# A change to a kernel

A Trainium2 kernel in Tile. Each change is traced through the code before it is run; then its result is given, and at the end why.

## The inputs

From the reference program:

~~~python
D_MODEL = 1024
BATCH = 1
SEQ = 128
DEPTH = 2
DEC_BATCH = 1
DEC_SEQ = 512
PAST_LEN = 128
GRID_W = 64
MIX_W = D_MODEL // 2
N_BRANCH = 3
A_HEADS = 4
A_HEAD_DIM = MIX_W // (2 * A_HEADS)
ROPE_THETA = 10000.0
Q_BLOCK = 128
B_HEADS = 4
B_VDIM = MIX_W // B_HEADS
B_KDIM = B_VDIM // 2
GLA_RANK = 16
GLA_TAU = 16.0
GLA_CHUNK = 32
S5_W = MIX_W
S5_GROUP = 16
S5_G = S5_W // S5_GROUP
S5_P = 64
FFN_DIM = -(-8 * D_MODEL // (3 * 256)) * 256
EPS = 1e-6
IN_WIDTHS = (MIX_W, MIX_W, MIX_W, B_HEADS * B_KDIM, B_HEADS * B_KDIM, MIX_W, MIX_W, 2 * GLA_RANK, S5_W, N_BRANCH * D_MODEL)
IN_DIM = sum(IN_WIDTHS)
kernel_name = "hybrid_diffattn_gla_s5_dit_step"
~~~

The reference program's inputs, by name, type and shape:

~~~text
x_prompt: float32 [1, 128, 1024]
x_sample: float32 [1, 512, 1024]
cache_diff_k: float32 [1, 2, 128, 4, 2, 64]
cache_diff_v: float32 [1, 2, 128, 4, 128]
state_gla: float32 [1, 2, 2, 4, 64, 128]
state_s5: float32 [1, 2, 2, 2, 32, 64]
c: float32 [1, 1024]
c_ctx: float32 [1024]
w_mod: float32 [2, 1024, 6144]
b_mod: float32 [2, 6144]
norm1_g: float32 [2, 1024]
norm2_g: float32 [2, 1024]
w_in: float32 [2, 1024, 6688]
diff_qn_g: float32 [2, 64]
diff_kn_g: float32 [2, 64]
diff_lam: float32 [2, 4, 64]
diff_subln_g: float32 [2, 128]
gla_wa2: float32 [2, 2, 16, 256]
gla_ba: float32 [2, 2, 256]
gla_on_g: float32 [2, 128]
s5_lam_re: float32 [2, 2, 32, 64]
s5_lam_im: float32 [2, 2, 32, 64]
s5_log_dt: float32 [2, 2, 32]
s5_b_re: float32 [2, 2, 32, 64, 16]
s5_b_im: float32 [2, 2, 32, 64, 16]
s5_c_re: float32 [2, 2, 32, 16, 64]
s5_c_im: float32 [2, 2, 32, 16, 64]
s5_d: float32 [2, 512]
s5_w_glu: float32 [2, 512, 1024]
s5_b_glu: float32 [2, 1024]
w_branch: float32 [2, 3, 512, 1024]
w_out: float32 [2, 1024, 1024]
w_ffn_gate: float32 [2, 1024, 2816]
w_ffn_up: float32 [2, 1024, 2816]
w_ffn_down: float32 [2, 2816, 1024]
~~~

## The kernel

This version passes the check below. Parts that the changes do not touch are left out, as marked.

~~~python
import math
from contextlib import ExitStack
import numpy as np
import concourse.bass as bass
import concourse.tile as tile
from concourse import mybir
from concourse._compat import with_exitstack
F32 = mybir.dt.float32
F32R = mybir.dt.float32r
U8 = mybir.dt.uint8
I32 = mybir.dt.int32
AF = mybir.ActivationFunctionType
ALU = mybir.AluOpType
AX = mybir.AxisListType
PSUM = bass.MemoryType.PSUM
DRAM = bass.MemoryType.DRAM
P = 128
L = 2
D = 1024
NP = 128
NS = 512
T = NP + NS
HT = T // 2
# ... lines 24 to 27 left out
SP_ = 82
RV = 1024 + 8 * SP_
RW = RV + 1280
# ... lines 31 to 37 left out
def tile_hybrid(ctx: ExitStack, tc: tile.TileContext, i: dict, o: dict):
    nc = tc.nc
    act, dve, pool, pe, sync = nc.scalar, nc.vector, nc.gpsimd, nc.tensor, nc.sync
    cp = ctx.enter_context(tc.tile_pool(name="cp", bufs=1))
    big = ctx.enter_context(tc.tile_pool(name="big", bufs=1))
    wp = ctx.enter_context(tc.tile_pool(name="wp", bufs=2))
    psd = ctx.enter_context(tc.tile_pool(name="psd", bufs=2, space=PSUM))
    psm = ctx.enter_context(tc.tile_pool(name="psm", bufs=2, space=PSUM))
    dr = ctx.enter_context(tc.tile_pool(name="dr", bufs=1, space=DRAM))
    pss = ctx.enter_context(tc.tile_pool(name="pss", bufs=1, space=PSUM))
    def ps_m(name):
        return psm.tile([P, 2, 512], F32, tag="m", name=name)
    def ps_t(name):
        return pss.tile([P, 2, 512], F32, tag="t", name=name)
    def flat(ps):
        return ps.rearrange("p a b -> p (a b)")
    def hs(hf):
        return slice(hf * HT, (hf + 1) * HT)
    def load(pool_, ap, name, dt=F32, tag=None, bufs=None):
# ... lines 57 to 64 left out
    x = big.tile([P, DC, T], F32, tag="xm", name="x0")
    sync.dma_start(x, i["xT"])
    vec = load(cp, i["vec"], "vec")
    ident = load(cp, i["ident"], "ident")
# ... lines 69 to 73 left out
    rope = cp.tile([P, 2, NS], F32, name="rope")
    def V(l, name, j=0, n=1):
        b = VEC[name][0] + j
        return vec[:, l, b:b + n]
# ... lines 78 to 95 left out
                    wt = (mp or wp).tile([P, 4, 256], F32, tag="raw", name=f"wm{l}_{r}_{kc}", bufs=8 if mp else 3)
# ... lines 97 to 126 left out
    def wload(ap, n, pool_=None):
        k = cnt[0]
        cnt[0] += 1
        raw = wp.tile([P, 1024], F32, tag="raw", name=f"raw{k}", bufs=3)
        sync.dma_start(raw[:, :n], ap)
        hi = (pool_ or wp).tile([P, 1024], F32R, tag="whi", name=f"whi{k}")
# ... lines 133 to 135 left out
    def dense_half(w, off, kcs, xh, xl, hf):
# ... lines 137 to 139 left out
        ps = psd.tile([P, 512], F32, tag="d", name=f"pd{k}")
        last = len(kcs) - 1
        for n, kc in enumerate(kcs):
            wh = hi[:, off + n * P:off + (n + 1) * P]
            wl = lo[:, off + n * P:off + (n + 1) * P]
            for j, (ww, xx) in enumerate(((wh, xh), (wh, xl), (wl, xh))):
                pe.matmul(ps[:, :HT], ww, xx[hf][:, kc, :], start=(n == 0 and j == 0), stop=(n == last and j == 2))
        return ps[:, :HT]
# ... lines 148 to 153 left out
        dense_mm(wload(ap, 1024), 0, list(range(8)), xh, xl, fn)
    def dense_group(pool_, items, xh, xl, pre, mid):
        ws = [wload(ap, 1024, pool_ if n < len(items) - 2 else None) for n, (ap, fn) in enumerate(items)]
        pre()
        for hf in range(2):
            for w, (ap, fn) in zip(ws, items):
                fn(hf, dense_half(w, 0, list(range(8)), xh, xl, hf))
            if hf == 0:
                mid()
# ... lines 163 to 169 stand in the diff
        k = n * nm
        v, y, t1 = (sm[0:w, j, 0:k] for j in range(3))
        dve.tensor_scalar_add(v, pc[0:w, 0:k], EPS)
        dve.tensor_scalar(y.bitcast(I32), v.bitcast(I32), -0.5, RSEED, op0=ALU.mult, op1=ALU.add)
        for _ in range(3):
# ... lines 175 to 180 stand in the diff
            else:
                for m in range(2):
                    pe.matmul(out[m * 64:m * 64 + 64, t * w:(t + 1) * w],
                              y[:, t * 2 + m:t * 2 + m + 1].to_broadcast([w, 64]), ident[0:w, 0:w],
                              start=True, stop=True, tile_position=(0, m * 64))
    def pair(name):
        return [[big.tile([P, DC, HT], F32R, tag=f"h{w}{hf}", name=f"h{w}{hf}{name}") for hf in range(2)] for w in "hl"]
    class Norm:
        def __init__(self, x, a, sh, name):
            self.x, self.a, self.sh, self.name = x, a, sh, name
            self.st = ExitStack()
            self.tp = self.st.enter_context(tc.tile_pool(name=f"n{name}", bufs=1, reuse_waits="tile", side="right"))
# ... lines 193 to 195 left out
        def stats(self, hf):
            x, tp, name = self.x, self.tp, self.name
            acc = tp.tile([P, HT], F32, tag="nacc", name=f"nacc{name}{hf}", bufs=2)
            for c in range(DC):
                if c == 0:
                    act.square(acc, x[:, c, hs(hf)])
                else:
                    sq = tp.tile([P, HT], F32, tag="nt", name=f"nsq{name}{c}{hf}", bufs=self.nb)
# ... lines 204 to 208 left out
        def apply(self, hf):
            a, sh, tp, name = self.a, self.sh, self.tp, self.name
            hh, hl = self.h[0][hf], self.h[1][hf]
# ... lines 212 to 234 left out
    def s5_tables(l, tb, tabs):
        R_d = dr.tile([8, P, RW], F32, name=f"R_d{l}")
        Z_d = dr.tile([32, 32, 240], F32, name=f"Z_d{l}")
# ... lines 238 to 243 left out
        def sm(name, n=32):
            return tb.tile([P, n], F32, tag="s_" + name, name=f"{name}_{l}", bufs=1)
# ... lines 246 to 286 left out
        for _ in range(3):
# ... lines 288 to 295 left out
        def double(X, k, n=None):
# ... lines 297 to 299 left out
        def powers(name, n, r, i_):
            X = tb.tile([P, 2, 32, n], F32, tag=name, name=f"{name}_{l}", bufs=1)
            pool.memset(X[:, 0, :, 0:1], 1.0)
            pool.memset(X[:, 1, :, 0:1], 0.0)
            dve.tensor_copy(X[:, 0, :, 1], r)
            dve.tensor_copy(X[:, 1, :, 1], i_)
            double(X, 1)
            double(X, 2)
            double(X, 4, min(4, n - 5))
            return X
# ... lines 310 to 312 left out
        E64 = tb.tile([P, 2, 32], F32, tag="E64", name=f"E64_{l}", bufs=1)
        cmul(E64[:, 0], E64[:, 1], E8[:, 0, :, 7], E8[:, 1, :, 7], E8[:, 0, :, 1], E8[:, 1, :, 1], tt[:, :, 0], dve, dve)
        PP = tb.tile([P, 2, 32, 10], F32, tag="PP", name=f"PP_{l}", bufs=1)
        pool.memset(PP, 0.0)
        PW = tb.tile([P, 2, 32, 8], F32, tag="PW", name=f"PW_{l}", bufs=1)
        for ri in range(2):
            act.copy(PP[0:64, ri, :, 0:9], PA[0:64, ri])
            act.copy(PP[64:P, ri, :, 1:10], PA[64:P, ri, :, ::-1])
            act.copy(PW[0:64, ri], PA[0:64, ri, :, 7::-1])
            act.copy(PW[64:P, ri], PA[64:P, ri, :, 0:8])
        yield
        for e in range(8):
            gs = slice(e * 4, e * 4 + 4)
            R = tb.tile([P, RW], F32, tag="R", name=f"R{l}_{e}", bufs=2)
            Wt = R[:, 0:1024]
            PH = R[:, 1024:RV].rearrange("p (a b c) -> p a b c", a=2, b=4)
            Vc = R[:, RV:].rearrange("p (g r x o) -> p g r x o", g=4, r=2, o=16)
            tp_ = tb.tile([P, 4, 8, 8], F32, tag="Z", name=f"tp{l}_{e}", bufs=1)
            for rows, w0, w1 in ((slice(0, 64), 17, 0), (slice(64, P), 0, 65)):
                def o64(j):
                    return PH[rows, j, :, w0:w0 + 64].rearrange("p g (a b) -> p g a b", a=8)
                def e1(j):
                    return E1[rows, j, gs, 0:8].unsqueeze(2).to_broadcast([64, 4, 8, 8])
                def e8(j):
                    return E8[rows, j, gs].unsqueeze(3).to_broadcast([64, 4, 8, 8])
                cmul(o64(0), o64(1), e8(0), e8(1), e1(0), e1(1), tp_[rows], dve, dve)
                for j in range(2):
                    act.copy(PH[rows, j, :, w0 + 64:w0 + 65], E64[rows, j, gs].unsqueeze(2))
                    act.copy(PH[rows, j, :, w1:w1 + 17], PH[rows, j, :, w0:w0 + 17])
            bcr = bc8[:, e]
            FBt = tb.tile([P, 2, 4, 32], F32, tag="FB", name=f"FB{l}_{e}", bufs=2)
            pool.memset(FBt[:, :, :, 16:32], 0.0)
            FB = FBt[:, :, :, 0:16]
            tm = tb.tile([P, 4, 10, 16], F32, tag="tm", name=f"tm{l}_{e}", bufs=2)
            tf = tm[:, :, 0, :]
            def fb(j):
                return f[:, j * 32 + e * 4:j * 32 + e * 4 + 4].unsqueeze(2).to_broadcast([P, 4, 16])
            cmul(FB[:, 0], FB[:, 1], bcr[:, 0], bcr[:, 1], fb(0), fb(1), tf, dve, dve)
            Wc = tb.tile([P, 4, 2, 8, 16], F32, tag="Wc", name=f"Wc{l}_{e}", bufs=2)
            def pw(t, n):
                return t.unsqueeze(3).to_broadcast([P, 4, n, 16])
            def mid(t, n):
                return t.unsqueeze(2).to_broadcast([P, 4, n, 16])
            cmul(Wc[:, :, 0], Wc[:, :, 1], pw(PW[:, 0, gs], 8), pw(PW[:, 1, gs], 8),
                 mid(FB[:, 0], 8), mid(FB[:, 1], 8), tm[:, :, 0:8], pool, pool)
            cr, ci = mid(bcr[:, 2], 10), mid(bcr[:, 3], 10)
            tv = tb.tile([P, 4, 10, 16], F32, tag="tm", name=f"tv{l}_{e}", bufs=2)
            dve.tensor_mul(Vc[:, :, 0], cr, pw(PP[:, 0, gs], 10))
            dve.tensor_mul(tv, ci, pw(PP[:, 1, gs], 10))
            dve.tensor_sub(Vc[:, :, 0], Vc[:, :, 0], tv)
            dve.tensor_mul(Vc[:, :, 1], cr, pw(PP[:, 1, gs], 10))
            dve.tensor_mul(tv, ci, pw(PP[:, 0, gs], 10))
            v1 = Vc[:, :, 1].rearrange("p g x o -> p g (x o)")
            dve.scalar_tensor_tensor(v1, v1, -1.0, tv.rearrange("p g x o -> p g (x o)"), op0=ALU.mult, op1=ALU.subtract)
            pt = ps_m(f"pwt{l}_{e}")
            for g in range(4):
                for ri in range(2):
                    pe.transpose(pt[:, g // 2, ((g % 2) * 2 + ri) * P:((g % 2) * 2 + ri + 1) * P],
                                 Wc[:, g, ri].rearrange("p s i -> p (s i)"), ident)
            act.copy(Wt, pt.rearrange("p a b -> p (a b)"))
            pool.dma_start(R_d[e], R)
            pk = ps_m(f"pk{l}_{e}")
            for ri in range(2):
                for g in range(4):
                    for d, rows, at in ((0, slice(0, 64), 0), (1, slice(64, P), 2)):
                        pe.matmul(pk[32 * g:32 * g + 32, d, 0:P], FBt[rows, ri, g, :],
                                  Vc[rows, g, ri, at:at + 8, :].rearrange("p x o -> p (x o)"),
                                  start=(ri == 0), stop=(ri == 1), tile_position=(64 * d, 32 * g))
            Z = tb.tile([P, 240], F32, tag="Z", name=f"Z{l}_{e}", bufs=1)
            act.copy(Z[:, 0:128], pk[:, 1, 0:128])
            act.copy(Z[:, 128:240], pk[:, 0, 16:128])
            dve.tensor_add(Z[:, 112:128], Z[:, 112:128], pk[:, 0, 0:16])
            pool.dma_start(Z_d[gs].rearrange("g i c -> (g i) c"), Z)
            yield
        for s in range(8):
            pool.dma_start(M_d[s * 16:(s + 1) * 16], Z_d[:, 0:16, (7 - s) * 16:(7 - s) * 16 + P].rearrange("g i c -> i g c"))
    def gla_chunk(l, c, hh, hl, gp, ld, r_sb, wa2, ob, kab, st=None):
        def tD(role, shape, bufs=1):
            return gp.tile(shape, F32, tag="g_" + role, name=f"{role}_{l}_{c}", bufs=bufs)
        def tU(role, name, bufs=2):
            return gp.tile([P, T], F32, tag="g_" + role, name=f"{name}_{l}_{c}", bufs=bufs)
        bcrc = tD("bcrc", [P, 2, T])
        qk = tD("qk", [P, 2, T])
        vf0 = tU("u", "vf0", 3)
        items = [(ld(2 + c), lambda hf, ps: act.copy(qk[:, 0, hs(hf)], ps)),
                 (ld(c), lambda hf, ps: act.mul(qk[:, 1, hs(hf)], ps, 0.125)),
                 (ld(4 + 2 * c), lambda hf, ps: act.copy(vf0[:, hs(hf)], ps))]
        if st:
            st(items)
        for d in range(2):
            j = d * 2 + c
            ps = ps_m(f"pla{l}_{j}")
            for hf in range(2):
                pe.matmul(ps[:, hf, :HT], wa2[32 * j:32 * j + 32, :], r_sb[32 * j:32 * j + 32, hf * HT:(hf + 1) * HT],
                          start=True, stop=True, tile_position=(32 * j, 0))
            ps = ps[:, :, :HT]
# ... lines 409 to 414 left out
            for t in range(5):
                ts_ = slice(t * P, (t + 1) * P)
                if d == 0:
                    dve.tensor_tensor_scan(bcrc[:, 0, ts_], ones, mn[:, ts_], 0.0, ALU.mult, ALU.add)
                else:
                    dve.tensor_tensor_scan(bcrc[:, 1, ts_][:, ::-1], ones, mn[:, ts_][:, ::-1], 0.0, ALU.mult, ALU.add)
        if not st:
            for ap, fn in items:
                dense(ap, hh, hl, fn)
        vt = tD("vt", [P, 5, 256])
        for hd in range(2):
            vf = tU("u", "vf1", 3) if hd else vf0
            if hd:
                dense(ld(5 + 2 * c), hh, hl, lambda hf, ps: act.copy(vf[:, hs(hf)], ps))
            pt = flat(ps_t(f"pvt{l}_{c}_{hd}"))
            for t in range(5):
                pe.transpose(pt[:, t * P:(t + 1) * P], vf[:, t * P:(t + 1) * P], ident)
# ... lines 432 to 438 stand in the diff
            act.activation(dec[:, d, :].unsqueeze(2), ends[d], AF.Exp, scale=1.0 / 16)
        act.activation(XD, XD, AF.Exp, scale=1.0 / 16)
        pool.tensor_mul(XD, XD, qk[:, 0:1, :].to_broadcast([P, 2, T]))
        kdT = tD("ka", [P, 2, 5, P], kab)
        for d in range(2):
            pt = flat(ps_t(f"pkd{l}_{c}_{d}"))
            for t in range(5):
                pe.transpose(pt[:, t * P:(t + 1) * P], XD[:, d, t * P:(t + 1) * P], ident)
            act.copy(kdT[:, d], pt[:, :T].rearrange("p (t e) -> p t e", t=5))
        S = tD("S", [P, 2, 5, P])
        sync.dma_start(S[:, 0, 1, :], i["sgla"][l, :, 0, c, :])
        sync.dma_start(S[:, 1, 4, :], i["sgla"][l, :, 1, c, :])
        for stp in range(4):
            pS = ps_t(f"pS{l}_{c}_{stp}")
            for d in range(2):
                t = (0, 1, 2, 3)[stp] if d == 0 else (0, 4, 3, 2)[stp]
                for hd in range(2):
                    pe.matmul(pS[hd * 64:hd * 64 + 64, d, 0:P], kdT[:, d, t, hd * 64:hd * 64 + 64],
                              vt[:, t, hd * P:(hd + 1) * P], start=True, stop=True, tile_position=(0, hd * 64))
                if stp == 0:
                    act.copy(S[:, d, 0, :], pS[:, d, 0:P])
                    sync.dma_start(o["gla"][l, d, :, c, :], S[:, d, 0, :])
                else:
                    nx = t + 1 if d == 0 else t - 1
                    dve.scalar_tensor_tensor(S[:, d, nx, :], S[:, d, t, :], dec[:, d, t:t + 1], pS[:, d, 0:P],
                                             op0=ALU.mult, op1=ALU.add)
        at = tD("ka", [P, 5, 2, P], kab)
        for lev in range(8):
            if l == 0:
                step("m0b")
# ... lines 469 to 475 stand in the diff
                rb = rv[:, :, 1, 0:1].to_broadcast([P, nb, h])
                dve.tensor_sub(kx[:, :, 0], rf, bv[:, :, 0])
                dve.tensor_sub(qx[:, :, 1], bv[:, :, 1], rf)
                dve.tensor_sub(qx[:, :, 0], rv[:, :, 0], rb)
                dve.tensor_sub(kx[:, :, 1], rb, rv[:, :, 1])
                act.activation(X, X, AF.Exp, scale=1.0 / 16)
                pool.tensor_mul(X[:, 0], X[:, 0], qk[:, 0])
                dve.tensor_mul(X[:, 1], X[:, 1], qk[:, 1])
                km, qm = X[:, 0], X[:, 1]
            else:
                q2 = tU("u", "q2", 3)
                act.mul(q2, qk[:, 1], 2.0)
# ... lines 488 to 495 stand in the diff
                dst = at[:, tg[0]:tg[-1] + 1].rearrange("p t r k -> p r t k")
                if lev == 0:
                    act.copy(dst, src)
# ... lines 499 to 505 stand in the diff
            rows = slice(hd * 64, hd * 64 + 64)
            bgs = tU("bg", f"bg{hd}", 1)
            def bgf(hf, ps):
                act.activation(bgs[:, hs(hf)], ps, AF.Tanh, scale=0.5)
                dve.scalar_tensor_tensor(bgs[:, hs(hf)], bgs[:, hs(hf)], 1.0, ps, op0=ALU.add, op1=ALU.mult)
            dense(ld(8 + 2 * c + hd), hh, hl, bgf)
            po = ps_m(f"po{l}_{c}_{hd}")
            for t in (1, 2, 3, 4, 0):
                dst = po[:, 0, (t - 1) * P:t * P] if t else po[:, 1, 0:P]
                ts_ = slice(t * P, (t + 1) * P)
                pe.matmul(dst, vt[:, t, hd * P:(hd + 1) * P], at[:, t, hd, :], start=True, stop=(t == 0))
                if t:
                    for d in range(2):
                        pe.matmul(dst, S[rows, d, t, :], qE[rows, d, ts_], start=False, stop=(d == 1))
            sq = tU("u", f"sq{hd}", 3)
            act.square(sq[:, 0:NP], po[:, 1, 0:P])
            act.square(sq[:, NP:T], po[:, 0, :])
            pn = flat(ps_t(f"pn{l}_{c}_{hd}"))
            rstd(sq, P, 5, 1, 3, f"g{l}_{c}_{hd}", pn)
            rs = tU("u", f"rs{hd}", 3)
            dve.tensor_mul(rs, bgs, pn[:, :T])
            on = V(l, "on")
            k = 2 * c + hd
            obf = ob[:, k, :]
            dve.scalar_tensor_tensor(obf[:, 0:NP], po[:, 1, 0:P], on, rs[:, 0:NP], op0=ALU.mult, op1=ALU.mult)
            dve.scalar_tensor_tensor(obf[:, NP:T], po[:, 0, :], on, rs[:, NP:T], op0=ALU.mult, op1=ALU.mult)
    def att_raw(l, h, w, hh, hl, araw, ld):
# ... lines 533 to 566 stand in the diff
        segs = [(kn, 0, NP, 0, 0)] if qt == 0 else [(ck[:, h], 0, NP, 0, 0), (kn, NP, 192, 0, NP), (kn, HT, HT, 1, 0)]
        E, st = [], ap_.tile([P, 8], F32, tag="st", name=f"st{l}_{h}_{qt}", bufs=3)
        for m in range(2):
            rows = slice(m * 64, m * 64 + 64)
            pS = ps_m(f"ps{l}_{h}_{qt}_{m}")
            for src, a, n, bank, off in segs:
                pe.matmul(pS[:, bank, off:off + n], qn[rows, q0:q0 + P], src[rows, a:a + n], start=True, stop=True)
            e = ap_.tile([P, T], F32, tag="a_E", name=f"E{qt}{m}_{l}_{h}", bufs=4)
            if qt == 0:
                sv, ev = pS[:, 0, 0:NP], e[:, 0:NP]
            else:
                sv, ev = pS[:, :, :HT], h2(e)
            dve.reduce_max(st[:, m:m + 1], sv, axis=AX.X if qt == 0 else AX.XY)
            dve.tensor_scalar_mul(st[:, m:m + 1], st[:, m:m + 1], -0.125)
            act.activation(ev, sv, AF.Exp, scale=0.125, bias=st[:, m:m + 1], accum_out=st[:, 2 + m:3 + m])
            E.append(e)
        return E, st
    def att_b(l, h, qt, ap_, qkv, cv, lamt, oT, ES):
        qn, kn, vt = qkv
        E, st = ES
        q0 = qt * P
        nk = NP if qt == 0 else T
        dve.reciprocal(st[:, 4:6], st[:, 2:4])
        dve.tensor_mul(st[:, 6:7], st[:, 5:6], lamt)
        dve.tensor_scalar_mul(E[1][:, :nk], E[1][:, :nk], st[:, 6:7])
        dve.scalar_tensor_tensor(E[0][:, :nk], E[0][:, :nk], st[:, 4:5], E[1][:, :nk], op0=ALU.mult, op1=ALU.add)
        pw = flat(ps_t(f"pw{l}_{h}_{qt}"))
        for t in range(nk // P):
            pe.transpose(pw[:, t * P:(t + 1) * P], E[0][:, t * P:(t + 1) * P], ident)
        WT = ap_.tile([P, T], F32, tag="a_WT", name=f"WT{qt}_{l}_{h}", bufs=1)
        act.copy(WT[:, :nk], pw[:, :nk])
        po = pw[:, 640:768]
        for t in range(nk // P):
# ... lines 600 to 607 stand in the diff
        dve.scalar_tensor_tensor(oT, oT, subg_of[l], pn[:, :T], op0=ALU.mult, op1=ALU.mult)
    subg_of = {}
    def s5_alloc(l, e, sp):
        Vt = sp.tile([P, 8, P], F32, tag="s_V", name=f"V{l}_{e}", bufs=2)
        M = sp.tile([P, 4, P], F32, tag="s_M", name=f"M{l}_{e}", bufs=2)
        PH = sp.tile([P, 2, 4, SP_], F32, tag="s_PH", name=f"PH{l}_{e}", bufs=2)
        W = sp.tile([P, 4, 2, P], F32, tag="s_W", name=f"W{l}_{e}", bufs=2)
        return W, PH, M, Vt
    def s5_load(e, tiles, tabs):
        W, PH, M, Vt = tiles
        sync.dma_start(W.rearrange("p a b c -> p (a b c)"), tabs[0][e, :, 0:1024])
        sync.dma_start(PH.rearrange("p a b c -> p (a b c)"), tabs[0][e, :, 1024:RV])
    def s5_load2(e, tiles, tabs):
        W, PH, M, Vt = tiles
        sync.dma_start(M, tabs[1][:, e * 4:e * 4 + 4, :])
        sync.dma_start(Vt, tabs[0][e, :, RV:].rearrange("p (g x) -> p g x", g=8)[:, :, 16:144])
    def s5_pre(l, e, sp, r8, tiles, ut, s0, fs):
        gs = slice(e * 4, e * 4 + 4)
        u = ut[e // 4][:, (e % 4) * 4:(e % 4) * 4 + 4, :]
        W, PH, M, Vt = tiles
        def tU(role, name, bufs=2):
            return sp.tile([P, 2, 4, SP_], F32, tag="s_" + role, name=f"{name}{l}_{e}", bufs=bufs)
        DEC = sp.tile([P, 4, SP_], F32, tag="s_DEC", name=f"DEC{l}_{e}", bufs=2)
        pool.tensor_mul(DEC, dmask.unsqueeze(1).to_broadcast([P, 4, SP_]),
                        r8[:, e * 4:e * 4 + 4].unsqueeze(2).to_broadcast([P, 4, SP_]))
        pd = ps_m(f"pds{l}_{e}")
        for g in range(4):
            for ri in range(2):
                pe.matmul(pd[:, ri, g * 81:(g + 1) * 81], W[:, g, ri, :], u[:, g, :], start=True, stop=True)
        pdv = pd[:, :, 0:324].rearrange("p r (g n) -> p r g n", g=4)
        dS = tU("dS", "dS")
        act.copy(dS[0:64, :, :, 1:17], pdv[0:64, :, :, 0:16])
# ... lines 640 to 662 stand in the diff
            op(H[hi, ri, :, 80::-1], P1[hi, ri, :, 0:81], P2[hi, 1 - ri, :, 0:81])
            op(fs[hi, ri, gs].unsqueeze(2), P1[hi, ri, :, 81:82], P2[hi, 1 - ri, :, 81:82])
        pool.tensor_copy(fs[lo, :, gs].unsqueeze(3), H[lo, :, :, 16:17])
        return u, H, M, Vt
    def s5_post(l, e, ctx_, ysb, y_d):
        u, H, M, Vt = ctx_
        py = flat(ps_t(f"py{l}_{e}"))
        for g in range(4):
            dst = py[:, g * 81:(g + 1) * 81]
            pe.matmul(dst, M[:, g, :], u[:, g, :], start=True, stop=False)
            for ri in range(2):
                mm = pe.matmul(dst, Vt[:, 2 * g + ri, :], H[:, ri, g, 0:81], start=False, stop=(ri == 1))
        act.copy(ysb[:, e * 4:e * 4 + 4, :].rearrange("p g n -> p (g n)"), py[:, 0:324])
        if e % 4 == 3:
            for t in range(8):
                pool.dma_start(y_d[(e // 4) * 16:(e // 4) * 16 + 16, :, t, :].rearrange("g o n -> o g n"),
                               ysb[t * 16:(t + 1) * 16, (e // 4) * 16:(e // 4) * 16 + 16, :])
        return mm
    def run_layer(l, nm, mod, tabs, fill, ffn_fill, after):
        wsel = i["w_in"]
        def ld(j):
            return wsel[l, j]
        hh, hl = nm.h
        x = nm.x
        xsrc = i["xT"] if l == 0 else dr.tile([P, DC, T], F32, name=f"xs{l}")
        if l:
            pool.dma_start(xsrc, x)
        u_d = dr.tile([8, 512, 81], F32, name=f"u_d{l}")
        y_d = dr.tile([32, 16, 8, 81], F32, name=f"y_d{l}")
        lam_init = 0.8 - 0.6 * math.exp(-0.3 * l)
        with ExitStack() as st:
            lp = st.enter_context(tc.tile_pool(name=f"lp{l}", bufs=1, reuse_waits="tile"))
            lt = lp.tile([P, 8], F32, tag="lt", name=f"lt{l}")
            hv = lp.tile([P, 8], F32, tag="hv", name=f"hv{l}")
            dve.tensor_scalar_mul(hv, V(l, "bglu", 0, 8), 0.5)
            dve.tensor_scalar_mul(V(l, "on"), V(l, "on"), 0.5)
            dve.tensor_scalar_mul(lt[:, 5:6], V(l, "sub"), 1.0 - lam_init)
            subg_of[l] = lt[:, 5:6]
            mg = big.tile([P, DC, T], F32, tag="xm", name=f"mg{l}")
            ob = lp.tile([P, 4, 648], F32, tag="of", name=f"ob{l}")[:, :, 0:T]
# ... lines 703 to 714 left out
            def branch(r, ohl_, ds, first):
                for dp in ds:
                    w = wload(i["w_branch"][l, r, dp], 1024)
                    for s in range(2):
                        d = dp * 2 + s
                        if first:
                            dense_mm(w, s * 512, list(range(4)), *map(halves, ohl_), lambda hf, ps: dve.scalar_tensor_tensor(
                                mg[:, d, hs(hf)], mg[:, d, hs(hf)], 1.0, ps, op0=ALU.add, op1=ALU.mult))
                        else:
                            g = lp.tile([P, 8 * 81], F32, tag="G", name=f"G{l}_{r}_{d}", bufs=2)
                            gate(r, d, g)
                            def fin(hf, ps):
                                dve.scalar_tensor_tensor(g[:, hs(hf)], g[:, hs(hf)], 1.0, ps, op0=ALU.add, op1=ALU.mult)
                                pool.tensor_add(mg[:, d, hs(hf)], mg[:, d, hs(hf)], g[:, hs(hf)])
                            dense_mm(w, s * 512, list(range(4)), *map(halves, ohl_), fin)
            def ohl(pool_, name, tag="o"):
                return (pool_.tile([P, 4, T], F32R, tag=tag + "h", name=f"{tag}h{name}{l}"),
                        pool_.tile([P, 4, T], F32R, tag=tag + "l", name=f"{tag}l{name}{l}"))
# ... lines 733 to 735 left out
            def early():
# ... lines 737 to 740 left out
                if l == 0:
                    with tc.tile_pool(name=f"cw{l}", bufs=1, reuse_waits="tile") as cw:
# ... lines 743 to 755 left out
            def gla(gp, kab):
# ... lines 757 to 762 left out
                else:
                    with tc.tile_pool(name=f"gw{l}", bufs=2, reuse_waits="tile") as gw:
                        gla_chunk(l, 0, hh, hl, gp, ld, r_sb, wa2, ob, kab,
                                  lambda items: dense_group(gw, [r_it] + items, hh, hl, lambda: nm.stats(1), lambda: nm.apply(1)))
                if l > 0:
                    early()
                gla_chunk(l, 1, hh, hl, gp, ld, r_sb, wa2, ob, kab)
# ... lines 770 to 772 left out
                close_tabs()
            arp = st.enter_context(tc.tile_pool(name=f"ar{l}", bufs=1, reuse_waits="tile"))
            with tc.tile_pool(name=f"gp{l}", bufs=1, reuse_waits="tile") as gp:
                gla(gp, 2)
            if l == 0:
                drain("m0b")
            def araw(name):
                return arp.tile([P, T], F32, tag="araw", name=name, bufs=3)
# ... lines 781 to 790 stand in the diff
                ysb = lp.tile([P, 4, 648], F32, tag="of", name=f"ysb{l}").rearrange("p a (b n) -> p (a b) n", n=81)
                sync.dma_start(s0, i["ss5"][l])
                for q in range(2):
                    for s in range(8):
# ... lines 795 to 818 stand in the diff
                och = ohl(yp, "c", "oc")
                ydv = y_d.rearrange("g o t n -> (g o) t n")
                def y_chunk(c):
                    yc = yp.tile([P, 8, 81], F32, tag="yc", name=f"yc{l}_{c}", bufs=1)
                    tt = yp.tile([P, 8, 81], F32, tag="yt", name=f"yt{l}_{c}", bufs=2)
                    sync.dma_start(tt, u_d[:, c * P:(c + 1) * P, :].rearrange("s p n -> p s n"))
                    sync.dma_start(yc, ydv[c * P:(c + 1) * P])
                    ycf = yc.rearrange("p s n -> p (s n)")
                    t = tt.rearrange("p s n -> p (s n)")
                    dve.scalar_tensor_tensor(ycf, t, V(l, "s5d", c), ycf, op0=ALU.mult, op1=ALU.add)
                    act.square(t, ycf)
                    dve.tensor_scalar(t, t, 0.044715, 1.0, op0=ALU.mult, op1=ALU.add)
                    dve.tensor_mul(t, t, ycf)
                    act.activation(t, t, AF.Tanh, scale=0.7978845608028654)
                    dve.scalar_tensor_tensor(ycf, t, 1.0, ycf, op0=ALU.add, op1=ALU.mult)
# ... lines 834 to 838 left out
                def glu_block(c):
                    w = wload(i["w_glu"][l, c], 1024)
                    t = yp.tile([P, 648], F32, tag="yt", name=f"gt{l}_{c}", bufs=2)
                    dense_mm(w, 512, list(range(4)), *map(halves, yh), lambda hf, ps: act.activation(
                        t[:, hs(hf)], ps, AF.Tanh, scale=0.25, bias=hv[:, 4 + c:5 + c]))
                    av = yp.tile([P, 648], F32, tag="yc", name=f"ga{l}_{c}", bufs=1)
                    def glu(hf, ps):
                        dve.tensor_scalar(av[:, hs(hf)], ps, 0.25, hv[:, c:c + 1], op0=ALU.mult, op1=ALU.add)
                        dve.scalar_tensor_tensor(av[:, hs(hf)], t[:, hs(hf)], 1.0, av[:, hs(hf)], op0=ALU.add, op1=ALU.mult)
                    dense_mm(w, 0, list(range(4)), *map(halves, yh), glu)
                    split(och[0][:, c, :], och[1][:, c, :], av[:, 0:T])
                oa = lp.tile([P, 4, 648], F32, tag="of", name=f"oa{l}")[:, :, 0:T]
                with tc.tile_pool(name=f"ap{l}", bufs=1, reuse_waits="tile") as ap_:
                    ck = load(ap_, i["ck"][l], f"ck{l}", tag="ck")
                    cv = load(ap_, i["cv"][l], f"cv{l}", tag="cv")
                    lv = ap_.tile([P, 2, 2, 64], F32, tag="lv", name=f"lv{l}")
                    sync.dma_start(lv.rearrange("p a b k -> p (a b) k"), i["lamv"][:, l])
                    dve.tensor_mul(lv[:, :, 0], lv[:, :, 0], lv[:, :, 1])
                    dve.reduce_sum(lt[:, 0:2], lv[:, :, 0], axis=AX.X)
                    act.activation(lt[:, 2:4], lt[:, 0:2], AF.Exp)
# ... lines 859 to 865 stand in the diff
                        if n + 1 < 20:
                            h1, q1 = units[n + 1]
# ... lines 868 to 876 stand in the diff
                        if h == 1 and qt < 2:
                            for c in ((0, 1), (2, 3))[qt]:
                                glu_block(c)
                        if n in (9, 12, 15, 18):
                            branch(2, och, ((9, 12, 15, 18).index(n),), False)
                oah = ohl(lp2, "a")
                split4(oah, oa)
                branch(0, oah, range(4), False)
# ... lines 885 to 888 left out
        x2 = big.tile([P, DC, T], F32, tag="xm", name=f"x2_{l}")
# ... lines 890 to 893 left out
        with tc.tile_pool(name=f"wo{l}", bufs=4, reuse_waits="tile") as wo:
# ... lines 895 to 897 left out
            for hf in range(2):
                for c in range(4, 8):
                    resid(x, c, hf, dense_half(ws[c - 4], 0, k8, mgh, mgl, hf), mod["g1"])
                if hf == 0:
                    nm = Norm(x, mod["a2"], mod["sh2"], f"b{l}")
                    nm.stats(0)
                    nm.apply(0)
        hh, hl = nm.h
        with tc.tile_pool(name=f"fp{l}", bufs=1, reuse_waits="tile") as fp:
            groups = [[0, 1]] + [list(range(2 + g * 4, 6 + g * 4)) for g in range(5)]
            for gi, grp in enumerate(groups):
# ... lines 909 to 925 left out
                if not gi:
                    with tc.tile_pool(name=f"fw{l}", bufs=2, reuse_waits="tile") as fw:
# ... lines 928 to 936 left out
                else:
                    ffn_fill(6)
                    with tc.tile_pool(name=f"wd{l}", bufs=4, reuse_waits="tile") as wd:
# ... lines 940 to 948 left out
        for _ in range(n):
            next(gens[name], None)
    def drain(name):
        for _ in gens[name]:
            pass
    def open_tabs(l):
        tb = tb_st.enter_context(tc.tile_pool(name=f"tb{l}", bufs=1, reuse_waits="tile", side="right"))
# ... lines 956 to 960 left out
    with tc.tile_pool(name="m0", bufs=1, reuse_waits="tile") as mp:
# ... lines 962 to 971 left out
        mraw = mp.tile([P, 1024], F32, tag="raw", name="mraw", bufs=8)
# ... lines 973 to 994 left out
    def first(l, x):
        mod = mod_of(l)
        nm = Norm(x, mod["a1"], mod["sh1"], f"a{l}")
# ... lines 998 to 1004 left out
    nm = run_layer(0, nm0, mod_of(0), tabs, fill0, ffn_fill, lambda x: first(1, x))
    y_out(run_layer(1, nm, mod_of(1), tabs, lambda: None, lambda gi: None, lambda x: y_out(x, 0)), 1)
def _blk(w):
    K, M = w.shape[-2:]
# ... lines 1009 to 1028 left out
    put("qn", np.tile(a["diff_qn_g"], (1, 2)).T[:, :, None])
    put("kn", np.tile(a["diff_kn_g"], (1, 2)).T[:, :, None])
# ... lines 1031 to 1104 left out
def _post(r):
    f = np.ascontiguousarray
    y = r["y"].transpose(2, 1, 0).reshape(T, D)
    dk = r["dk"].reshape(L, 4, 2, 64, NP).transpose(0, 4, 1, 2, 3)[None]
# ... lines 1109 to 1124 left out
~~~

## The check

Each version is built for the chip and then run in the instruction-level simulator with its race detector on. The run must end, and the outputs must be finite and agree with the reference within bounds. A version can fail by a data race, a semaphore race, a deadlock, NaN or inf, wrong values, a read of memory that it has not written, or a refusal by the build. The simulator fills memory that was never written with NaN and refuses most reads of bytes that still belong to an earlier tile. Tile gives a tile its slot at its first write; tiles of one tag take their slots in the order in which the code first writes them, while other ready work may be reordered; a deadlock over slots is found when the kernel is built.

## Change 1, to the kernel above

~~~diff
--- before.py
+++ after.py
@@ -163,7 +163,9 @@
     def h2(ap):
         return ap.rearrange("p (a b) -> p a b", a=2)
     def rstd(sq, w, n, nm, col, name, pt):
-        out, pc = pt[:, 0:n * w], pt[:, 1000:1010]
+        rstd_b(rstd_a(sq, w, n, nm, col, name, pt), w, n, nm, pt)
+    def rstd_a(sq, w, n, nm, col, name, pt):
+        pc = pt[:, 1000:1010]
         for t in range(n):
             pe.matmul(pc[0:w, t * nm:(t + 1) * nm], sq[:, t * w:(t + 1) * w], avg[:, col:col + nm], start=True, stop=True)
         sm = cp.tile([P, 3, 10], F32, tag="rsm", name="rsm" + name, bufs=2)
@@ -175,6 +177,9 @@
             dve.tensor_mul(t1, v, y)
             dve.scalar_tensor_tensor(t1, t1, -0.5, y, op0=ALU.mult, op1=ALU.mult)
             dve.scalar_tensor_tensor(y, t1, 1.5, y, op0=ALU.add, op1=ALU.mult)
+        return y
+    def rstd_b(y, w, n, nm, pt):
+        out = pt[:, 0:n * w]
         for t in range(n):
             if nm == 1:
                 pe.transpose(out[:, t * w:(t + 1) * w], y[:, t:t + 1].to_broadcast([w, P]), ident[0:w, 0:w])
@@ -432,7 +437,7 @@
             act.copy(vt[:, :, hd * P:(hd + 1) * P], pt[:, :T].rearrange("p (t e) -> p t e", t=5))
         b5 = bcrc.rearrange("p d (t k) -> p d t k", t=5)
         ends = (b5[:, 0, :, 127:128], b5[:, 1, :, 0:1])
-        XD = tD("X", [P, 2, T], 2)
+        XD = tD("X", [P, 2, T], 3)
         dec = gp.tile([P, 2, 5], F32, tag="dec", name=f"dec{l}_{c}", bufs=2)
         for d in range(2):
             dve.tensor_sub(XD[:, d].rearrange("p (t k) -> p t k", t=5), ends[d].to_broadcast([P, 5, P]), b5[:, d])
@@ -469,7 +474,7 @@
             if lev < 7:
                 h = LEVELS[lev]
                 nb = T // (2 * h)
-                X = tD("X", [P, 2, T], 2)
+                X = tD("X", [P, 2, T], 3)
                 bv, rv, kx, qx = (ap.rearrange("p (n w h) -> p n w h", w=2, h=h) for ap in
                                   (bcrc[:, 0], bcrc[:, 1], X[:, 0], X[:, 1]))
                 rf = bv[:, :, 0, h - 1:h].to_broadcast([P, nb, h])
@@ -488,8 +493,8 @@
                 km, qm = qk[:, 0], q2
             for tg in ((0, 1, 2), (3, 4)):
                 pa = ps_m(f"pa{l}_{c}_{lev}_{tg[0]}")
-                for r in range(2):
-                    for n, t in enumerate(tg):
+                for n, t in enumerate(tg):
+                    for r in range(2):
                         pe.matmul(pa[:, r, n * P:(n + 1) * P], km[r * 64:r * 64 + 64, t * P:(t + 1) * P],
                                   qm[r * 64:r * 64 + 64, t * P:(t + 1) * P], start=True, stop=True)
                 src = pa[:, :, 0:len(tg) * P].rearrange("p r (t k) -> p r t k", k=P)
@@ -499,7 +504,7 @@
                 else:
                     for r in range(2):
                         dve.copy_predicated(dst[:, r], masks[:, lev:lev + 1, :].to_broadcast([P, len(tg), P]), src[:, r])
-        qE = tD("qE", [P, 2, T])
+        qE = tD("X", [P, 2, T], 3)
         act.activation(qE, bcrc, AF.Exp, scale=1.0 / 16)
         pool.tensor_mul(qE, qE, qk[:, 1:2, :].to_broadcast([P, 2, T]))
         for hd in range(2):
@@ -533,34 +538,37 @@
         raw = araw(f"araw{l}_{h}_{w}")
         dense(ld(12 + w * 4 + h), hh, hl, lambda hf, ps: act.copy(raw[:, hs(hf)], ps))
         return raw
-    def att_pre(l, h, hh, hl, ap_, araw, ld, raws=None):
-        def tU(role, name, bufs=1):
-            return ap_.tile([P, T], F32, tag="a_" + role, name=f"{name}_{l}_{h}", bufs=bufs)
-        qkt = []
-        for w, gn in ((0, "qn"), (1, "kn")):
-            raw = raws[w] if raws else att_raw(l, h, w, hh, hl, araw, ld)
-            sq = tU("sq", f"sq{w}")
-            act.square(sq, raw)
-            pn = flat(ps_t(f"pqn{l}_{h}_{w}"))
-            rstd(sq, P, 5, 2, 0, f"q{l}_{h}_{w}", pn)
-            qn = tU("qn" if w == 0 else "kn", f"qn{w}", 2)
-            dve.scalar_tensor_tensor(qn, raw, V(l, gn), pn[:, :T], op0=ALU.mult, op1=ALU.mult)
-            if w == 1:
-                sync.dma_start(o["dk"][l, h], qn[:, 0:NP])
-            sw = tU("sq", f"sw{w}")
-            dve.stream_shuffle(sw[:, 0:NS], qn[:, NP:T], [j ^ 16 for j in range(32)])
-            dve.tensor_mul(sw[:, 0:NS], sw[:, 0:NS], rope[:, 1, :])
-            dve.tensor_mul(qn[:, NP:T], qn[:, NP:T], rope[:, 0, :])
-            dve.tensor_add(qn[:, NP:T], qn[:, NP:T], sw[:, 0:NS])
-            qkt.append(qn)
-        vraw = raws[2] if raws else att_raw(l, h, 2, hh, hl, araw, ld)
+    def att_qk(*args):
+        g = att_qk2(*args)
+        next(g)
+        return next(g)
+    def att_qk2(l, h, w, raw, pool_, sqp):
+        def tS(name):
+            return sqp.tile([P, T], F32, tag="a_sq", name=f"{name}{w}_{l}_{h}", bufs=1)
+        sq = tS("sq")
+        act.square(sq, raw)
+        pn = flat(ps_t(f"pqn{l}_{h}_{w}"))
+        y = rstd_a(sq, P, 5, 2, 0, f"q{l}_{h}_{w}", pn)
+        yield
+        rstd_b(y, P, 5, 2, pn)
+        qn = pool_.tile([P, T], F32, tag="a_kn" if w else "a_qn", name=f"qn{w}_{l}_{h}", bufs=1)
+        dve.scalar_tensor_tensor(qn, raw, V(l, "kn" if w else "qn"), pn[:, :T], op0=ALU.mult, op1=ALU.mult)
+        if w == 1:
+            sync.dma_start(o["dk"][l, h], qn[:, 0:NP])
+        sw = tS("sw")
+        dve.stream_shuffle(sw[:, 0:NS], qn[:, NP:T], [j ^ 16 for j in range(32)])
+        dve.tensor_mul(sw[:, 0:NS], sw[:, 0:NS], rope[:, 1, :])
+        pool.tensor_mul(qn[:, NP:T], qn[:, NP:T], rope[:, 0, :])
+        pool.tensor_add(qn[:, NP:T], qn[:, NP:T], sw[:, 0:NS])
+        yield qn
+    def att_v(l, h, vraw, pool_):
         sync.dma_start(o["dv"][l, h], vraw[:, 0:NP])
         pt = flat(ps_t(f"pavt{l}_{h}"))
         for t in range(5):
             pe.transpose(pt[:, t * P:(t + 1) * P], vraw[:, t * P:(t + 1) * P], ident)
-        vt = tU("vt", "vt", 2)
+        vt = pool_.tile([P, T], F32, tag="a_vt", name=f"vt_{l}_{h}", bufs=1)
         act.copy(vt, pt[:, :T])
-        return qkt[0], qkt[1], vt
+        return vt
     def att_a(l, h, qt, ap_, qkv, ck):
         qn, kn, vt = qkv
         q0 = qt * P
@@ -600,8 +608,8 @@
             vv = vt[:, t * P:(t + 1) * P] if (qt == 0 or t > 0) else cv[:, h * P:(h + 1) * P]
             pe.matmul(po, vv, WT[:, t * P:(t + 1) * P], start=(t == 0), stop=(t == nk // P - 1))
         act.copy(oT[:, q0:q0 + P], po)
-    def att_post(l, h, ap_, oT):
-        sq = ap_.tile([P, T], F32, tag="a_sq", name=f"sqo_{l}_{h}", bufs=1)
+    def att_post(l, h, sqp, oT):
+        sq = sqp.tile([P, T], F32, tag="a_sq", name=f"sqo_{l}_{h}", bufs=1)
         act.square(sq, oT)
         pn = flat(ps_t(f"pon{l}_{h}"))
         rstd(sq, P, 5, 1, 3, f"o{l}_{h}", pn)
@@ -640,23 +648,22 @@
         act.copy(dS[0:64, :, :, 18:82], pdv[0:64, :, :, 17:81])
         act.copy(dS[64:P, :, :, 81:65:-1], pdv[64:P, :, :, 0:16])
         act.copy(dS[64:P, :, :, 64:0:-1], pdv[64:P, :, :, 17:81])
-        dve.memset(dS[0:64, :, :, 0:1], 0.0)
-        dve.memset(dS[64:P, :, :, 65:66], 0.0)
-        dve.tensor_copy(dS[0:64, :, :, 17:18], s0[0:64, :, gs].unsqueeze(3))
-        dve.tensor_copy(dS[64:P, :, :, 0:1], s0[64:P, :, gs].unsqueeze(3))
-        P1, P2, H = tU("P1", "P1"), tU("P2", "P2"), tU("H", "H")
-        def rot():
-            fv = "p r g n -> p r (g n)"
-            for j, Pj in ((0, P1), (1, P2)):
-                dve.tensor_mul(Pj.rearrange(fv), dS.rearrange(fv),
-                               PH[:, j:j + 1].rearrange(fv).to_broadcast([P, 2, 4 * SP_]))
-        rot()
+        pool.memset(dS[0:64, :, :, 0:1], 0.0)
+        pool.memset(dS[64:P, :, :, 65:66], 0.0)
+        pool.tensor_copy(dS[0:64, :, :, 17:18], s0[0:64, :, gs].unsqueeze(3))
+        pool.tensor_copy(dS[64:P, :, :, 0:1], s0[64:P, :, gs].unsqueeze(3))
+        P1, P2, H = tU("P1", "P1", 1), tU("P2", "P2", 1), tU("H", "H")
+        for ri in range(2):
+            dve.tensor_mul(P1[:, ri], dS[:, ri], PH[:, 0])
+            dve.tensor_mul(P2[:, ri], dS[:, ri], PH[:, 1])
         dve.tensor_add(P1[:, 0], P1[:, 0], P2[:, 1])
         dve.tensor_sub(P1[:, 1], P1[:, 1], P2[:, 0])
         fl = "p g n -> p (g n)"
         for ri in range(2):
             dve.tensor_tensor_scan(dS[:, ri].rearrange(fl), DEC.rearrange(fl), P1[:, ri].rearrange(fl), 0.0, ALU.mult, ALU.add)
-        rot()
+        for ri in range(2):
+            dve.tensor_mul(P1[:, ri], dS[:, ri], PH[:, 0])
+            dve.tensor_mul(P2[:, ri], dS[:, ri], PH[:, 1])
         lo, hi = slice(0, 64), slice(64, P)
         for ri, op in ((0, dve.tensor_sub), (1, dve.tensor_add)):
             op(H[lo, ri], P1[lo, ri], P2[lo, 1 - ri])
@@ -781,10 +788,11 @@
             lp2 = st.enter_context(tc.tile_pool(name=f"lp2_{l}", bufs=1, reuse_waits="tile"))
             obh = ohl(lp2, "b")
             split4(obh, ob)
+            qkp = st.enter_context(tc.tile_pool(name=f"qk{l}", bufs=1, reuse_waits="tile"))
+            qkv = {0: [], 1: []}
             with tc.tile_pool(name=f"spa{l}", bufs=1, reuse_waits="tile", side="right") as spa, \
                     tc.tile_pool(name=f"spb{l}", bufs=1, reuse_waits="tile", side="right") as sp:
-                ts = {0: s5_alloc(l, 0, spa)}
-                ts[1] = s5_alloc(l, 1, spa)
+                ts = {e: s5_alloc(l, e, spa) for e in range(2)}
                 s0 = spa.tile([P, 2, 32], F32, tag="s0", name=f"s0_{l}")
                 fs = spa.tile([P, 2, 32], F32, tag="fs", name=f"fs{l}")
                 ut = [spa.tile([P, 16, 81], F32, tag="s_u", name=f"u{l}_{q}", bufs=2) for q in range(2)]
@@ -795,24 +803,37 @@
                         sync.dma_start(ut[q][s * 16:(s + 1) * 16],
                                        u_d[s, q * 256:(q + 1) * 256, :].rearrange("(g i) n -> i g n", i=16))
                     s5_load(q, ts[q], tabs[l])
+                raws = {}
+                def raw_fill(h, w):
+                    raws[h, w] = att_raw(l, h, w, hh, hl, araw, ld)
+                raw_fill(0, 0)
                 r8 = tabs[l][2]
                 s5_load2(0, ts[0], tabs[l])
                 prev = s5_pre(l, 0, sp, r8, ts[0], ut, s0, fs)
                 s5_load2(1, ts[1], tabs[l])
-                raw0 = []
                 for e in range(8):
                     nxt = s5_pre(l, e + 1, sp, r8, ts[e + 1], ut, s0, fs) if e < 7 else None
-                    mm = s5_post(l, e, prev, ysb, y_d)
                     if e < 6:
                         ts[e + 2] = s5_alloc(l, e + 2, spa)
                         s5_load(e + 2, ts[e + 2], tabs[l])
+                    mm = s5_post(l, e, prev, ysb, y_d)
+                    if e < 6:
                         s5_load2(e + 2, ts[e + 2], tabs[l])
                     prev = nxt
                     with tc.issue_after(mm.ins):
-                        if e in (0, 2, 4):
-                            raw0.append(att_raw(l, 0, e // 2, hh, hl, araw, ld))
-                        elif e < 7:
-                            branch(1, obh, ((1, 3, 5, 6).index(e),), True)
+                        if e in (0, 1):
+                            raw_fill(0, e + 1)
+                        elif e < 6:
+                            branch(1, obh, (e - 2,), True)
+                        else:
+                            raw_fill(1, e - 6)
+                        if e in (1, 3):
+                            qk = att_qk2(l, 0, e // 2, raws[0, e // 2], qkp, qkp)
+                            next(qk)
+                        elif e in (2, 4):
+                            qkv[0].append(next(qk))
+                        elif e == 5:
+                            qkv[0].append(att_v(l, 0, raws[0, 2], qkp))
                 sync.dma_start(o["s5"][l], fs)
             with tc.tile_pool(name=f"yp{l}", bufs=1, reuse_waits="tile") as yp:
                 yh = ohl(lp2, "y")
@@ -859,7 +880,6 @@
                     dve.tensor_sub(lt[:, 4:5], lt[:, 3:4], lt[:, 2:3])
                     dve.tensor_scalar_add(lt[:, 4:5], lt[:, 4:5], -lam_init)
                     lam = lt[:, 4:5]
-                    qkv = {0: att_pre(l, 0, hh, hl, ap_, araw, ld, raw0)}
                     units = [(h, qt) for h in range(4) for qt in range(5)]
                     es = {units[0]: att_a(l, 0, 0, ap_, qkv[0], ck)}
                     for n, (h, qt) in enumerate(units):
@@ -868,9 +888,12 @@
                             es[(h1, q1)] = att_a(l, h1, q1, ap_, qkv[h1], ck)
                         att_b(l, h, qt, ap_, qkv[h], cv, lam, oa[:, h, :], es.pop((h, qt)))
                         if qt == 1 and h < 3:
-                            qkv[h + 1] = att_pre(l, h + 1, hh, hl, ap_, araw, ld)
+                            p1 = ap_ if h % 2 == 0 else qkp
+                            qkv[h + 1] = [att_qk(l, h + 1, w, raws[1, w] if h == 0 else att_raw(l, h + 1, w, hh, hl, araw, ld), p1, qkp)
+                                          for w in range(2)]
+                            qkv[h + 1].append(att_v(l, h + 1, att_raw(l, h + 1, 2, hh, hl, araw, ld), p1))
                         if qt == 4:
-                            att_post(l, h, ap_, oa[:, h, :])
+                            att_post(l, h, qkp, oa[:, h, :])
                         if h == 0 and qt >= 3:
                             for c in ((0, 1), (2, 3))[qt - 3]:
                                 y_chunk(c)
~~~

### Trace

1. The diff, hunk by hunk.
 - `rstd` becomes `rstd_a` (matmuls into `pt[:, 1000:1010]`, the `rsm` chain on VectorE) and `rstd_b` (TensorE writes into `pt[:, 0:n*w]`).
 - `XD`, `X` and `qE` share tag `g_X` with 3 slots; the `g_qE` tag goes.
 - The `pa` matmul loops swap order (t outer, r inner).
 - `att_pre` is split into `att_qk2` (a generator that yields between `rstd_a` and `rstd_b`), `att_qk` and `att_v`; tags `a_sq`, `a_qn`, `a_kn`, `a_vt` have one slot, and two rope ops go to GpSimd.
 - `att_post` takes `sq` from another pool.
 - `s5_pre`: memsets and copies go to GpSimd, `P1`/`P2` drop to one slot, and `rot` becomes four 3-D multiplies.
 - The S5 loop: pool `qkp`, raw fills, `s5_alloc`/`s5_load` before `s5_post`, and `att_qk2` driven inside `issue_after`.
 - The unit loop: alternating pools for `qkv`.

2. `rstd` called whole. `rstd(...)` calls `rstd_b(rstd_a(...))`, so the order inside one call is the old one. `rstd_a` returns `y`, which is `sm[0:w, 1, 0:k]`, with k = 10 for n=5, nm=2. `rstd_b` reads `y[:, t * 2 + m]`, up to column 9. The shapes agree.

3. Tag `g_X`. Could three slots block? Per chunk the first writes go XD, X for lev 0 to 6, then qE: nine tiles. XD's last read is the `pkd` transposes, before the levels. Each X is last read by that level's `pa` matmuls. qE takes the slot of lev 4 or so, whose readers all precede it and need nothing of qE. It lives through both `hd` passes, and the next chunk's XD takes another slot. All are [P, 2, T]. This closes.

4. The `pa` swap. For tg (0,1,2) the order becomes (t0,r0), (t0,r1), (t1,r0) and so on. r=0 contracts over partitions 0–63 and writes `pa[:, 0]`, one bank; r=1 contracts over 64–127 and writes `pa[:, 1]`, the next bank, since each half is 512 fp32 = 2 KiB. Could two row tiles meet in one bank, which the Trainium skill's PSUM page says raises a collision? The bank index is r itself, so row tile and bank stay paired; each matmul is its own group with `start=True`, and nothing accumulates. Closed.

5. `s5_pre`. GpSimd operands are `dS` and `s0`, both SBUF, so its lack of PSUM access does not matter; `act.copy` still does the PSUM reads. Bytes: n=0 for lo, 65 for hi, 17 for lo, 0 for hi, the same four as before. `P1[:, ri]` = `dS[:, ri]*PH[:, 0]` equals the old broadcast. `P1` with one slot: the next e's first write follows the `op(H...)` and `fs` reads of the former, which wait on nothing later. Closed.

6. `s5_alloc` and `s5_load` before `s5_post`. At e=0, tile set 2 takes the slots of set 0. `s5_load` writes W and PH, which `s5_pre(0)` read last. M and Vt of set 0 are still read in `s5_post(0)`, but their new writer, `s5_load2(2)`, still comes after `s5_post`. Slots go at first write, so the earlier `tile()` call claims nothing.

7. Raw fills. `araw` has 3 slots: (0,0) before the loop, (0,1) at e=0, (0,2) at e=1, (1,0) at e=6, (1,1) at e=7. (1,0) needs the slot of (0,0), read last in the second half of `att_qk2` for w=0, at e=2. (1,1) needs (0,1), finished at e=4. `branch(1, obh, (e - 2,), True)` covers 0 to 3 for e=2..5. All four `first` blocks are issued.

8. `a_sq` across the yield. `sq` is read only by `rstd_a`, and `sw` comes after the yield. One slot serves. The `rsm` tile (2 slots) holds `y` across the yield, and no other `rstd` call stands between e=1 and e=2.

9. PSUM across the yield. `pn = flat(ps_t(...))` comes from `pss`, with `bufs=1`, and every `ps_t` shares tag "t". So there is one slot of two banks. PSUM has 8 banks: psd 2, psm 4, pss 2. The question is who else takes "t" between `rstd_a` and `rstd_b`.
 - e=1: after `s5_post(1)`, `next(qk)` runs `rstd_a`; its matmul into `pn[:, 1000:1010]` is the first write and takes the slot. The generator yields. `pn` has accessors to come: the `rstd_b` matmuls into `out` and the `dve.scalar_tensor_tensor` that reads `pn[:, :T]`.
 - e=2: `s5_pre(3)` uses `ps_m` only. Then `mm = s5_post(l, 2, ...)` executes `py = flat(ps_t(f"py{l}_{e}"))` and matmuls into it. Its first write needs the slot of `pn`, which is released only after all accessors of `pn`.
 - Still e=2, inside `with tc.issue_after(mm.ins)`: `qkv[0].append(next(qk))` traces `rstd_b`.

10. Could the scheduler move `rstd_b` ahead of `py`, since ready work may be reordered and the first writes (pn, then py) keep their order? Without further edges it could: `rstd_b` needs only `y`, `ident` and its already held slot. But `issue_after` gives each instruction that the block traces on `mm`'s engine an edge behind `mm`. `mm` is `pe.matmul(dst, Vt[...], H[...])`, the last one into `py`, on TensorE. The `rstd_b` instructions are `pe.matmul(out[...], y..., ident...)`, also on TensorE, and the generator body runs at the time of `next(qk)`, inside the block. So they come after `mm`.

11. The cycle by hand:
 - the first matmul of `py2` waits for the release of `pn`;
 - that release waits for the `rstd_b` matmuls;
 - these wait for `mm` of e=2, which writes `py2` and so needs its slot.
 No schedule breaks it: one slot, one engine, one explicit edge. The same shape recurs for w=1, with `rstd_a` at e=3, then `s5_post(4)`, then `rstd_b` under that `mm`. In `att_qk` the two `next` calls are adjacent with no `ps_t` between, so that path is free of it.

12. The remaining places. `qkv` pools alternate: head 0 in `qkp`, 1 in `ap_`, 2 in `qkp`, 3 in `ap_`. Head 2's first write comes at h=1, qt=1, after head 0's last unit. `att_v` reads `raws[0, 2]`, written at e=1, before e=5. The two rope ops on GpSimd read and write SBUF only.

13. Weighing. The `g_X` sharing, the bank order, the S5 reordering and the raw slots close. The held `pn` across `s5_post` is certain on every schedule, in the first layer already, and is met while slots are assigned at build, before any value is computed. The forecast is a deadlock over the single "t" slot.

Verdict before the run: it deadlocks (chance of passing: 4 in 100).

### Result

The version deadlocked.

~~~text
DeadlockException: Deadlock detected!
Tile x2_0_8216 (needed by I-8217, InstDMACopy from kernel.py::914) is waiting for a slot of tag 'xm' of pool 'big' (bufs=1); all of that tag's slots are held by mg0_495.
Tile M0_4_4189 (needed by I-4208, InstDMACopy from kernel.py::630) is waiting for a slot of tag 's_M' of pool 'spa0' (bufs=2); all of that tag's slots are held by M0_2_3923, M0_3_4046.
Tile V0_4_4188 (needed by I-4209, InstDMACopy from kernel.py::631) is waiting for a slot of tag 's_V' of pool 'spa0' (bufs=2); all of that tag's slots are held by V0_2_3922, V0_3_4045.
Tile whi94_4509 (needed by I-4511, InstTensorCopy from kernel.py::124) is waiting for a slot of tag 'whi' of pool 'wp' (bufs=2); all of that tag's slots are held by whi84_4212, whi89_4363.
Tile py0_2_4194 (needed by I-4195, InstMatmult from kernel.py::679) is waiting for a slot of tag 't' of pool 'pss' (bufs=1); all of that tag's slots are held by pqn0_0_0_4128.
Tile raw107_4860 (needed by I-4861, InstDMACopy from kernel.py::131) is waiting for a slot of tag 'raw' of pool 'wp' (bufs=3); all of that tag's slots are held by raw104_4779, raw94_4507, raw99_4651.
Tile DEC0_7_4722 (needed by I-4723, InstTensorTensor from kernel.py::639) is waiting for a slot of tag 's_DEC' of pool 'spb0' (bufs=2); all of that tag's slots are held by DEC0_5_4443, DEC0_6_4587.
Tile H0_4_4311 (needed by I-4327, InstTensorTensor from kernel.py::669) is waiting for a slot of tag 's_H' of pool 'spb0' (bufs=2); all of that tag's slots are held by H0_2_4025, H0_3_4168.
Tile P10_5_4463 (needed by I-4466, InstTensorTensor from kernel.py::657) is waiting for a slot of tag 's_P1' of pool 'spb0' (bufs=1); all of that tag's slots are held by P10_4_4309.
Tile P20_5_4464 (needed by I-4467, InstTensorTensor from kernel.py::658) is waiting for a slot of tag 's_P2' of pool 'spb0' (bufs=1); all of that tag's slots are held by P20_4_4310.
[cut]
~~~

## Trying a fix

Steps 9 to 11 found it: py0_2_4194 (I-4195) waits for the one 't' slot, held by pqn0_0_0_4128. Only y in SBUF must cross the yield, so rstd_b needs its own later PSUM tile. One line mends w=0 and w=1 alike; the message is cut.

~~~diff
--- before.py
+++ after.py
@@ -551,4 +551,5 @@
         y = rstd_a(sq, P, 5, 2, 0, f"q{l}_{h}_{w}", pn)
         yield
+        pn = flat(ps_t(f"pqb{l}_{h}_{w}"))
         rstd_b(y, P, 5, 2, pn)
         qn = pool_.tile([P, T], F32, tag="a_kn" if w else "a_qn", name=f"qn{w}_{l}_{h}", bufs=1)
~~~

The first tile now ends with the read of pc into v, before the yield, so py can take the slot; pqb is first written after mm and ends with the multiply into qn. PSUM stays at 8 banks and rsm has two slots for the held y. The remaining risk is a second fault that the deadlock hid, such as SBUF space for qkp beside the S5 pools, or a slot elsewhere; the printed counts close. Chance of passing: 88 in 100.

The patched version passed the check.

The pass confirms that releasing `pn` before the yield breaks the cycle and that the check finds no second fault behind it; the patched version was not run on a chip. The patch cures the fault for the check and keeps the split, but each `att_qk2` call now takes tag `t` twice, so in the S5 loop `rstd_b` also waits until `py` is read. "Only y in SBUF must cross the yield" is too narrow: `raw` crosses it too. No printed place shows the same slip.

## Why change 1 failed

The rule is that a tile whose tag has no free slot waits for every access to the tile that holds the slot it needs, here the only one, so no such access may be ordered behind an instruction that needs the later tile. It follows from the slot rule and from the description of `issue_after`. Before the change `att_pre` ran `rstd` whole and read `pn` at once, so no `py` fell between its halves.

On a chip. The build stops while the instructions are being ordered, so no program exists and nothing reaches a chip.

The trace in hindsight. Steps 9 to 11 decided it, and they hold. Step 10, that only the edge stops `rstd_b` from running ahead, rests on the described behaviour of `issue_after`; the message names the slot, not the edge. The failing run did not show the recurrence for w=1 in step 11, but the patched line serves both values of w. The first build stopped before anything ran, so it settled none of the closings of steps 3 to 8 and 12; the pass of the patched version agrees with them as a whole, without testing any one alone.

To carry over. When a routine is split at a yield, check whether a tile, in SBUF or PSUM, stays live across it, whether code in between first writes enough tiles of its tag to need that slot, and whether an `issue_after` edge or a dependency puts the second half behind that code.
